# A change to a kernel

A Trainium2 kernel in raw Bass. Each change is traced through the code before it is run; then its result is given, and at the end why.

## The inputs

From the reference program:

~~~python
D_MODEL = 1024
BATCH = 1
SEQ = 512
DEPTH = 1
DEC_BATCH = 8
DEC_SEQ = 16
PAST_LEN = 256
CHUNK = 64
Q_BLOCK = 128
N_HEADS = 8
QK_HEAD_DIM = 64
V_HEAD_DIM = 2 * QK_HEAD_DIM
ATTN_WIDTH = N_HEADS * V_HEAD_DIM
D_RNN = 1024
N_RNN_BLOCKS = 8
RNN_BLOCK = D_RNN // N_RNN_BLOCKS
CONV_WIDTH = 4
RG_C = 8.0
N_GROUPS = 4
EXPERTS_PER_GROUP = 4
N_EXPERTS = N_GROUPS * EXPERTS_PER_GROUP
TOP_K_IN_GROUP = 2
D_EXPERT = 512
N_BRANCHES = 2
EPS = 1e-6
Q_COLS = N_HEADS * 2 * QK_HEAD_DIM
K_COLS = N_HEADS * 2 * QK_HEAD_DIM
V_COLS = ATTN_WIDTH
IN_WIDTH = Q_COLS + K_COLS + V_COLS + 2 * D_RNN + N_BRANCHES * D_MODEL
kernel_name = 'hybrid_diffattn_rglru_hmoe_stream_step'
~~~

The reference program's inputs, by name, type and shape:

~~~text
x_prompt: float32 [1, 512, 1024]
x_sample: float32 [8, 16, 1024]
cache_k: float32 [1, 8, 256, 8, 2, 64]
cache_v: float32 [1, 8, 256, 8, 128]
state_conv: float32 [1, 8, 3, 1024]
state_rnn: float32 [1, 8, 1024]
norm1_g: float32 [1, 1024]
w_in: float32 [1, 1024, 7168]
lambda_q1: float32 [1, 64]
lambda_k1: float32 [1, 64]
lambda_q2: float32 [1, 64]
lambda_k2: float32 [1, 64]
subln_g: float32 [1, 128]
w_attn_proj: float32 [1, 1024, 1024]
conv_w: float32 [1, 4, 1024]
conv_b: float32 [1, 1024]
w_rg_a: float32 [1, 8, 128, 128]
b_rg_a: float32 [1, 1024]
w_rg_i: float32 [1, 8, 128, 128]
b_rg_i: float32 [1, 1024]
rg_lambda: float32 [1, 1024]
w_rnn_proj: float32 [1, 1024, 1024]
b_gate: float32 [1, 2048]
w_out: float32 [1, 1024, 1024]
norm2_g: float32 [1, 1024]
w_group: float32 [1, 1024, 4]
b_group: float32 [1, 4]
w_router: float32 [1, 1024, 16]
b_router: float32 [1, 16]
w1: float32 [1, 16, 1024, 512]
w3: float32 [1, 16, 1024, 512]
w2: float32 [1, 16, 512, 1024]
final_norm_g: float32 [1024]
~~~

## The kernel

This version passes the check below. Parts that the changes do not touch are left out, as marked.

~~~python
from contextlib import ExitStack
import numpy as np
import concourse.bass as bass
from concourse import mybir
F32 = mybir.dt.float32
I32 = mybir.dt.int32
F32R = mybir.dt.float32r
ACT = mybir.ActivationFunctionType
ALU = mybir.AluOpType
AX = mybir.AxisListType
P = 128
D = 1024
KT = D // P
SEQ, NS, DS, PAST = 512, 8, 16, 256
NQ = SEQ // P
TOK = SEQ + NS * DS
TT = TOK // P
# ... lines 18 to 20 left out
NG, EG = 4, 4
NE = NG * EG
FE = 512
# ... lines 24 to 29 left out
NSEL = 2 * TOK
OVMAX = (NSEL - NE) // P
NBLK = NE + OVMAX
CREDIT = 1
GELU_C = float(np.sqrt(2.0 / np.pi))
R_CW, R_CB, R_BA, R_BI, R_LAM, R_GA, R_GR, R_N1 = 0, 4, 5, 6, 7, 8, 9, 10
# ... lines 36 to 43 stand in the diff
    p = np.arange(P)
    c[:, K_ID:K_ID + P] = np.eye(P)
    c[:, K_ONE:K_ONE + P] = 1.0
    c[:, K_TRI:K_TRI + P] = p[:, None] < p[None, :]
# ... lines 48 to 52 left out
    c[0, K_MASKV:K_MASKV + 64] = -BIG
    for g in range(2):
        for r in range(P):
            c[4 * g + b4[r], K_IND + g * P + r] = 1.0
# ... lines 57 to 63 stand in the diff
    def __init__(self, eng, sem, start=0):
        self.eng, self.sem, self.base, self.n = eng, sem, start, 0
    def at(self, base):
        self.base, self.n = base, 0
    def __call__(self, ins):
        self.n += 1
        ins.then_inc(self.sem, 1)
        self.eng.wait_ge(self.sem, self.base + self.n)
def build(nc, A, O):
    top = ExitStack()
    with top:
        def sb(name, shape, dt=F32, ctx=top):
            return ctx.enter_context(nc.sbuf_tensor(name, shape, dt))
        def sem(name):
            return top.enter_context(nc.semaphore(name))
        bank = [top.enter_context(nc.psum_tensor(f"bank{i}", [P, 512], F32)) for i in range(8)]
        cst = sb("cst", [P, NK])
        ident = cst[:, K_ID:K_ID + P]
# ... lines 82 to 84 left out
        subln = sb("subln", [P, 1])
        lam = sb("lam", [P, 8])
# ... lines 87 to 94 stand in the diff
        xh = sb("xh", [P, KT, TOK], F32R, ctx=mid)
        xl = sb("xl", [P, KT, TOK], F32R, ctx=mid)
        st1 = ExitStack()
        xt = sb("xt", [P, TT, D], ctx=st1)
# ... lines 99 to 101 left out
        srow = sb("srow", [32, D], ctx=st1)
        lvec = sb("lvec", [P, 4, DH], ctx=st1)
        ljunk = sb("ljunk", [P, 2, DH], ctx=st1)
        lsum = sb("lsum", [P, 4], ctx=st1)
# ... lines 106 to 115 stand in the diff
        xn_turned, xnT_out, xh_ready = sem("xn_turned"), sem("xnT_out"), sem("xh_ready")
        lam_dots, lam_exps, sp_in, sp_exp = sem("lam_dots"), sem("lam_exps"), sem("sp_in"), sem("sp_exp")
# ... lines 118 to 120 left out
        with nc.Block() as block:
            @block.sync
            def _(sp_):
                sp_.dma_start(cst[:, :], A["shape_constants"]).then_inc(cst_in, 16)
# ... lines 125 to 134 left out
                for i, n in enumerate(("lambda_q1", "lambda_k1", "lambda_q2", "lambda_k2")):
                    sp_.dma_start(lvec[:, i, :], A[n].to_broadcast([P, DH])).then_inc(lam_in, 16)
                sp_.dma_start(subln[:, :], A["subln_g"].rearrange("l d -> d l")).then_inc(lam_in, 16)
                sp_.wait_ge(zidx_set, 1)
                sp_.dma_start(idx_d.rearrange("(b p) o -> b (p o)", p=P), zidx[:, :]).then_inc(idx_zeroed, 16)
                sp_.wait_ge(idx_zeroed, 16)
# ... lines 141 to 154 stand in the diff
                    act.wait_ge(x_in, 16 * TT)
                    nc.scalar.activation(sq1[:, :], xt[:, t, :], ACT.Square, accum_out=ss1[:, 0, t:t + 1]) \
# ... lines 157 to 159 left out
                nc.scalar.activation(ss1[:, 1, :], ss1[:, 0, :], ACT.Sqrt, scale=1.0 / D,
                                     bias=eps_t[:, 0:1]).then_inc(roots1, 1)
                for u in range(2 * TT):
                    act.wait_ge(xnT_out, u + 1)
                    nc.scalar.activation(part(xh, u), part(xnT, u), ACT.Copy).then_inc(xh_ready, 1)
# ... lines 165 to 169 left out
            def _(dve):
                chain = Chain(dve, dve1)
                nc.vector.memset(eps_t[:, :], EPS).then_inc(eps_set, 1)
# ... lines 173 to 221 left out
            def _(pe):
                pe.wait_ge(cst_in, 16)
                pe.wait_ge(rows_in, 16 * 9)
                for k in range(KT):
                    nc.tensor.transpose(bank[0][:, 16 * k:16 * k + NROW], prow[:, k * P:(k + 1) * P],
                                        ident[0:NROW, 0:NROW])
                    last = nc.tensor.transpose(bank[1][:, 32 * k:32 * k + 32], srow[:, k * P:(k + 1) * P],
                                               ident[0:32, 0:32])
                last.then_inc(cols_turned, 1)
                for t in range(TT):
                    pe.wait_ge(xn_ready, t + 1)
                    for half in range(2):
# ... lines 234 to 236 left out
                        for k in range(4):
                            last = nc.tensor.transpose(bank[2 + u % 4][:, k * P:(k + 1) * P],
# ... lines 239 to 246 left out
        raw = [sb(f"raw{i}", [P, KT, P], ctx=st2) for i in range(2)]
# ... lines 248 to 304 left out
        class Step:
            def __init__(self, i, h0, ahead=False):
                self.i, self.h0, self.par, self.h = i, h0, h0 % 2, i * 2 + h0
                self.first, self.last = isinstance(self.h, int) and self.h == 0, isinstance(self.h, int) and self.h == H - 1
                self.units = AHEAD if ahead else LAST if self.last else UNITS
                h = self.h
                self.u0 = 0 if ahead else h * len(UNITS) + len(AHEAD)
                self.a0 = 0 if ahead else h * len(by_act(UNITS)) + len(by_act(AHEAD))
                self.d0 = 0 if ahead else h * len(by_dve(UNITS)) + len(by_dve(AHEAD))
                self.before = [] if ahead else AHEAD if self.first else UNITS
                self.shift = 0 if ahead else len(AHEAD)
# ... lines 316 to 336 left out
        Q, K, V, XR, GR = range(5)
        ORDER = ((K, 0), (V, 0), (Q, 0), (XR, 0), (GR, 0), (K, 1), (V, 1), (Q, 1))
        STEP_ORDER = ((XR, 1, "xr1"), (GR, 1, "gr1"), (K, 2, "kv4"), (V, 2, "kv4"), (Q, 2, "q1"))
        with nc.Block() as block:
# ... lines 341 to 606 left out
            def _(act):
# ... lines 608 to 614 left out
                def turned(S, u, out, n):
                    act.wait_ge(pt_done, S.h * NT + (u + 1))
                    nc.scalar.activation(out, bank[5 + (S.par * NT + u) % 2][:, 0:n], ACT.Copy).then_inc(pt_out, 1)
# ... lines 618 to 631 left out
                def tail(h, par):
                    nc.scalar.activation(ra[:, :], thr[:, :], ACT.Tanh, bias=hcol[par][:, C_SP2:C_SP2 + 1],
                                         scale=hcol[par][:, C_SP2:C_SP2 + 1]).then_inc(decay, 1)
# ... lines 635 to 686 left out
            def _(dve):
                chain = Chain(dve, dve2)
                def row_max(S, u, n):
                    for m in range(2):
                        ins = nc.vector.tensor_reduce(stat[:, u, m:m + 1], bank[3 + m][:, 0:n], AX.X, ALU.max)
# ... lines 692 to 713 left out
                def conv(S):
                    cw = hcol[S.par]
                    xcs = xc[:, SEQ:TOK].rearrange("p (b q) -> p b q", q=DS)
                    for j in range(CW):
# ... lines 718 to 725 left out
                        ins = nc.vector.scalar_tensor_tensor(xcs, spad[:, :, j:j + DS], cw[:, j:j + 1],
# ... lines 727 to 764 left out
                def body(S):
# ... lines 766 to 775 left out
                    for g in range(2):
                        ins = nc.vector.tensor_scalar(selc[:, g, :], cst[:, K_SEL:K_SEL + 64],
# ... lines 778 to 825 left out
                    nc.vector.tensor_tensor(oraw[:, :, :], bank[7][:, :].rearrange("p (t c) -> p t c", c=DV),
                                            stat[:, 1:5, 6:7].to_broadcast([P, NQ, DV]), ALU.mult).then_inc(op_out, 1)
# ... lines 828 to 847 left out
def build_rest(nc, A, O, v):
    top, mid, bank, cst, ident, ones = (v[n] for n in ("top", "mid", "bank", "cst", "ident", "ones"))
    sb, sem, eps_t, pcol, subln = (v[n] for n in ("sb", "sem", "eps_t", "pcol", "subln"))
    xh, xl, yT, on, oTs, stc = (v[n] for n in ("xh", "xl", "yT", "on", "oTs", "stc"))
    xn2_d, idx_d, y_d, xp, xs = (v[n] for n in ("xn2_d", "idx_d", "y_d", "xp", "xs"))
    def sbr(name, shape, ctx, dt=F32):
        return ctx.enter_context(nc.sbuf_tensor(name, shape, dt, side="right"))
# ... lines 855 to 857 left out
    st3 = ExitStack()
# ... lines 859 to 862 left out
    wp = [sb(f"wp{i}", [P, 2, KT, P], ctx=st3) for i in range(2)]
    gcol = [sb(f"gcol{i}", [P, 2], ctx=st3) for i in range(2)]
    tg = sb("tg", [P, 2, TOK], ctx=st3)
    m1 = sb("m1", [P, TOK], ctx=st3)
# ... lines 867 to 872 stand in the diff
    x2_in, wo_in = sem("x2_in"), sem("wo_in")
    at_done, at_out, osq_ready, oms_done = sem("at_done"), sem("at_out"), sem("osq_ready"), sem("oms_done")
# ... lines 875 to 881 left out
    with nc.Block() as block:
        @block.sync
        def _(sp_):
# ... lines 885 to 890 left out
            def load_proj(n, par):
                for j, w in enumerate(("w_attn_proj", "w_rnn_proj")):
                    src = A[w][0].rearrange("(k p) n -> p k n", p=P)[:, :, bass.ds(n * P, P)]
                    sp_.dma_start(wp[par][:, j, :, :], src).then_inc(wp_in[par], 16)
# ... lines 895 to 902 left out
            with sp_.Fori(0, KT // 2 - 1) as i:
                for par in range(2):
# ... lines 905 to 907 left out
                    sp_.wait_ge(merged, CREDIT + i * 2 + (1 + par))
# ... lines 909 to 916 left out
        def _(pe):
# ... lines 918 to 936 left out
            with pe.Fori(0, KT // 2) as i:
                for par in range(2):
                    n = i * 2 + par
                    for j, kind in enumerate(KINDS):
                        if kind[0] == "g":
                            pe.wait_ge(mg_act, CREDIT + n * 4)
                            pe.wait_ge(g_split, n * 2 + (j + 1))
                        else:
                            if kind == "ap":
                                pe.wait_ge(wp_in[par], i * 48 + 48)
                            pe.wait_ge(mg_dve, CREDIT + n * 4)
                        for half in range(2):
                            out, s = bank[2 * j + half][:, 0:HALF], slice(half * HALF, (half + 1) * HALF)
                            for k in range(KT):
                                first, last = k == 0, k == KT - 1
# ... lines 952 to 955 left out
                                else:
                                    mm = nc.tensor.matmul(out, wp[par][:, j - 2, k, :],
                                                          (attnT if kind == "ap" else yT)[:, k, s],
                                                          start=first, stop=last)
                            mm.then_inc(mg_done, 1)
        @block.gpsimd
        def _(pool):
# ... lines 963 to 968 stand in the diff
                nc.gpsimd.tensor_tensor(gh[:, j, :, :], graw[:, j, :, :],
                                        zcol3[:, 0:1].rearrange("p (a b) -> p a b", a=1).to_broadcast([P, KT, P]),
                                        ALU.add).then_inc(g_highs, 1)
                pool.wait_ge(g_highs, n * 2 + (j + 1))
                nc.gpsimd.tensor_tensor(gl[:, j, :, :], graw[:, j, :, :], gh[:, j, :, :].bitcast(F32),
                                        ALU.subtract).then_inc(g_split, 1)
# ... lines 975 to 981 left out
        def _(act):
            for g in range(2):
                act.wait_ge(oms_done, g + 1)
                nc.scalar.activation(tg[:, g, 0:512], bank[g][:, :], ACT.Sqrt, scale=1.0 / DV,
                                     bias=eps_t[:, 0:1]).then_inc(oroot, 1)
            for h in range(H):
                act.wait_ge(at_done, h + 1)
                if h == 0:
                    act.wait_ge(oms_done, 2)
# ... lines 991 to 996 stand in the diff
                    act.wait_ge(wp_in[par], i * 48 + 48)
                    act.wait_ge(merged, CREDIT + n)
                    for j, kind in enumerate(KINDS):
                        for half in range(2):
# ... lines 1001 to 1003 left out
                            nc.scalar.activation(tg[:, j, half * HALF:(half + 1) * HALF],
                                                 bank[2 * j + half][:, 0:HALF], ACT.Tanh,
                                                 bias=gcol[par][:, j:j + 1], scale=0.5).then_inc(mg_act, 1)
        @block.vector
        def _(dve):
# ... lines 1009 to 1021 left out
            with dve.Fori(0, KT // 2) as i:
                for par in range(2):
                    n = i * 2 + par
                    for j, kind in enumerate(KINDS):
                        if kind[0] == "g":
                            continue
                        dst = m1 if kind[0] == "a" else m2
                        for half in range(2):
                            s = slice(half * HALF, (half + 1) * HALF)
                            dve.wait_ge(mg_done, n * NM + (2 * j + half + 1))
                            dve.wait_ge(mg_act, CREDIT + n * 4 + (2 * (j - 2) + half + 1))
# ... lines 1033 to 1035 left out
                    dve.wait_ge(mg_dve, CREDIT + n * 4 + 4)
# ... lines 1037 to 1040 left out
    w13 = [sb(f"w13_{i}", [P, 2, KT, FE]) for i in range(2)]
    w2b = [sb(f"w2_{i}", [P, FE // P, D]) for i in range(2)]
    wgt = sb("wgt", [P, 2, TT])
    slot = sb("slot", [P, 2, TT], I32)
    ovc = sb("ovc", [1, NE], I32)
    ovp = sb("ovp", [1, NE + 1], I32)
    w13_in = [sem(f"w13_in{i}") for i in range(2)]
    w2_in = [sem(f"w2_in{i}") for i in range(2)]
# ... lines 1049 to 1051 left out
    def load13(eng, e, par, s):
        for j, src in enumerate((w1s, w3s)):
            eng.dma_start(w13[par][:, j, :, :], src[bass.ds(e, 1)].rearrange("o p k f -> p (o k) f")).then_inc(s, 16)
    def load2(eng, e, par, s):
        eng.dma_start(w2b[par][:, :, :], w2s[bass.ds(e, 1)].rearrange("o p k n -> p (o k) n")).then_inc(s, 16)
    wo = sbr("wo", [P, KT, D], late)
    st4 = ExitStack()
# ... lines 1059 to 1061 left out
    sq4 = sb("sq4", [P, 512], ctx=st4)
    wr = sb("wr", [P, KT, NG + NE], ctx=st4)
    rb = sb("rb", [P, NG + NE], ctx=st4)
    lg = sb("lg", [P, TT, NG + NE], ctx=st4)
# ... lines 1066 to 1072 stand in the diff
    ss_ready, root4, rec4, xn2_ready = sem("ss_ready"), sem("root4"), sem("rec4"), sem("xn2_ready")
    xn2_stored = [sem(f"xn2_stored{i}") for i in range(2)]
# ... lines 1075 to 1077 left out
    with nc.Block() as block:
        @block.sync
        def _(sp_):
            sp_.dma_start(wo[:, :, :], A["w_out"][0].rearrange("(k p) n -> p k n", p=P)).then_inc(wo_in, 16)
            sp_.dma_start(g2[:, :], A["norm2_g"].to_broadcast([P, D])).then_inc(r_in, 16)
            sp_.dma_start(wr[:, :, 0:NG], A["w_group"][0].rearrange("(k p) n -> p k n", p=P)).then_inc(r_in, 16)
            sp_.dma_start(wr[:, :, NG:], A["w_router"][0].rearrange("(k p) n -> p k n", p=P)).then_inc(r_in, 16)
            sp_.dma_start(rb[:, 0:NG], A["b_group"].to_broadcast([P, NG])).then_inc(r_in, 16)
            sp_.dma_start(rb[:, NG:], A["b_router"].to_broadcast([P, NE])).then_inc(r_in, 16)
# ... lines 1087 to 1089 left out
            for t in range(TT):
                sp_.wait_ge(xn2_ready, t + 1)
                sp_.dma_start(xn2_d[t * P:(t + 1) * P, :], xn2[t % 2][:, :]).then_inc(xn2_stored[t % 2], 16)
# ... lines 1093 to 1144 left out
        def _(act):
            for t in range(TT):
# ... lines 1147 to 1149 left out
                for half in range(2):
                    ins = nc.scalar.activation(sq4[:, :], x2[:, t, half * 512:(half + 1) * 512], ACT.Square,
# ... lines 1152 to 1172 left out
        def _(dve):
# ... lines 1174 to 1194 left out
            def tt(out, a, b, op):
                chain(nc.vector.tensor_tensor(out, a, b, op))
            def ts(out, a, s1, s2, op0, op1=None):
                if op1 is None:
                    chain(nc.vector.tensor_scalar(out, a, s1, None, op0))
                else:
                    chain(nc.vector.tensor_scalar(out, a, s1, s2, op0, op1))
# ... lines 1202 to 1225 left out
            nc.vector.tensor_tensor(col(4), e2, e1, ALU.subtract).then_inc(gl_ready, 1)
            for g in range(NG):
                for k, f in enumerate((f1, f2)):
                    ins = nc.vector.tensor_tensor(oh[:, k, :, g * EG:(g + 1) * EG], f,
# ... lines 1230 to 1240 left out
            cnt, ov, pre, tmp = (ex[:, i, :] for i in range(4))
# ... lines 1242 to 1247 left out
            chain(nc.vector.tensor_copy(a, ov))
            for d in (1, 2, 4, 8):
                chain(nc.vector.tensor_copy(b[:, 0:d], a[:, 0:d]))
                tt(b[:, d:], a[:, d:], a[:, 0:NE - d], ALU.add)
# ... lines 1252 to 1273 stand in the diff
                chain(nc.vector.tensor_copy(slot[:, k, :], sm[:, :, 60 + k]))
            chain(nc.vector.tensor_copy(ovc[:, :], ov[0:1]))
            chain(nc.vector.tensor_copy(ovp[:, 0:NE], pre[0:1]))
            chain(nc.vector.tensor_copy(ovp[:, NE:], incl[0:1, NE - 1:NE]))
            chain(nc.vector.tensor_copy(toki[:, :], cst[:, K_TOK:K_TOK + TT]))
            nc.vector.memset(ex[:, 7, :], 0.0).then_inc(slots_ready, 1)
    st4.close()
# ... lines 1281 to 1520 stand in the diff
    sq6 = sb("sq6", [P, D], ctx=st6)
    yo = [sb(f"yo{i}", [P, D], ctx=st6) for i in range(2)]
# ... lines 1523 to 1596 left out
~~~

## The check

Each version is built for the chip and then run in the instruction-level simulator with its race detector on. The run must end, and the outputs must be finite and agree with the reference within bounds. A version can fail by a data race, a semaphore race, a deadlock, NaN or inf, wrong values, a read of memory that it has not written, or a refusal by the build. The simulator fills memory that was never written with NaN and refuses most reads of bytes that still belong to an earlier tile.

## Change 1, to the kernel above

~~~diff
--- before.py
+++ after.py
@@ -36,8 +36,8 @@
 NROW = 11
 C_SP2 = 11
 NCOL = 12
-K_ID, K_ONE, K_TRI, K_SEL, K_M0, K_M1, K_MASKQ, K_MASKV, K_IND, K_MST, K_EID, K_BLK, K_TOK = (
-    0, 128, 256, 384, 448, 449, 450, 578, 642, 898, 1026, 1042, 1051)
+K_ID, K_ONE, K_TRI, K_SEL, K_M0, K_M1, K_MASKQ, K_MASKV, K_IND, K_MST, K_EID, K_TOK = (
+    0, 128, 256, 384, 448, 449, 450, 578, 642, 898, 1026, 1042)
 NK = K_TOK + TT
 def shape_constants():
     c = np.zeros((P, NK), np.float32)
@@ -57,7 +57,6 @@
     for b in range(NS):
         c[b, K_MST:K_MST + P] = np.where(p // DS == b, 0.0, -BIG)
     c[:, K_EID:K_EID + NE] = np.arange(NE)
-    c[:, K_BLK:K_BLK + OVMAX] = np.arange(OVMAX)
     c[:, K_TOK:K_TOK + TT] = p[:, None] + P * np.arange(TT)
     return c
 class Chain:
@@ -87,8 +86,8 @@
         neglam, msign = lam[:, 0:1], lam[:, 1:2]
         eps_t = sb("eps_t", [P, 1])
         xn2_d = nc.dram_tensor("xn2_scratch", (TOK, D), F32, kind="Internal").ap()
-        idx_d = nc.dram_tensor("block_tokens", (NBLK * P, 1), I32, kind="Internal").ap()
-        y_d = nc.dram_tensor("block_outputs", (NBLK * P, D), F32, kind="Internal").ap()
+        idx_d = nc.dram_tensor("block_tokens", ((NBLK + 3) * P, 1), I32, kind="Internal").ap()
+        y_d = nc.dram_tensor("block_outputs", ((NBLK + 1) * P, D), F32, kind="Internal").ap()
         xp = A["x_prompt"].rearrange("b (t p) d -> p (b t) d", p=P)
         xs = A["x_sample"].rearrange("b s d -> (b s) d")
         mid = ExitStack()
@@ -106,10 +105,8 @@
         sq1 = sb("sq1", [P, D], ctx=st1)
         ss1 = sb("ss1", [P, 2, TT], ctx=st1)
         sp = sb("sp", [P, 6, KT], ctx=st1)
-        zidx = sb("zidx", [NBLK, P], I32, ctx=st1)
+        zidx = sb("zidx", [NBLK + 3, P], I32, ctx=st1)
         cst_in, x_in, rows_in, lam_in = sem("cst_in"), sem("x_in"), sem("rows_in"), sem("lam_in")
-        zero = sb("zero", [P, D], ctx=st1)
-        zero_set, y_zeroed = sem("zero_set"), sem("y_zeroed")
         idx_zeroed, zidx_set = sem("idx_zeroed"), sem("zidx_set")
         eps_set, squares, roots1 = sem("eps_set"), sem("squares"), sem("roots1")
         xn_ready, cols_turned, cols_out = sem("xn_ready"), sem("cols_turned"), sem("cols_out")
@@ -141,14 +138,9 @@
             @block.gpsimd
             def _(pool):
                 nc.gpsimd.memset(zidx[:, :], 0).then_inc(zidx_set, 1)
-                nc.gpsimd.memset(zero[:, :], 0.0).then_inc(zero_set, 1)
-                pool.wait_ge(zero_set, 1)
-                for b in range(NE, NBLK):
-                    pool.dma_start(y_d[b * P:(b + 1) * P, :], zero[:, :]).then_inc(y_zeroed, 16)
                 for u in range(2 * TT):
                     pool.wait_ge(xh_ready, u + 1)
                     nc.gpsimd.tensor_tensor(part(xl, u), part(xnT, u), part(xh, u).bitcast(F32), ALU.subtract)
-                pool.wait_ge(y_zeroed, 16 * OVMAX)
             @block.scalar
             def _(act):
                 for t in range(TT):
@@ -867,6 +859,8 @@
     m2 = sb("m2", [P, TOK], ctx=st3)
     srow2 = sb("srow2", [36, D], ctx=st3)
     zcol3 = sb("zcol3", [P, 1], ctx=st3)
+    zero = sb("zero", [P, D], ctx=st3)
+    zero_set, y_zeroed = sem("zero_set"), sem("y_zeroed")
     graw_in = [sem(f"graw_in{i}") for i in range(2)]
     wp_in = [sem(f"wp_in{i}") for i in range(2)]
     g_highs, g_split, zcol3_set = sem("g_highs"), sem("g_split"), sem("zcol3_set")
@@ -963,6 +957,7 @@
             for s in (mg_act, mg_dve, merged):
                 pool.sem_inc(s, CREDIT)
             nc.gpsimd.memset(zcol3[:, :], 0.0).then_inc(zcol3_set, 1)
+            nc.gpsimd.memset(zero[:, :], 0.0).then_inc(zero_set, 1)
             pool.wait_ge(zcol3_set, 1)
             def split_gate(n, j):
                 pool.wait_ge(graw_in[j], n * 16 + 16)
@@ -991,6 +986,10 @@
                 nc.scalar.activation(attnT[:, h, 0:SEQ], bank[4 + h % 4][:, :], ACT.Copy,
                                      scale=subln[:, 0:1]).then_inc(at_out, 1)
             act.wait_ge(os_norm, 2)
+            act.wait_ge(zero_set, 1)
+            for b in range(NE + 1, NBLK + 1):
+                act.dma_start(y_d[b * P:(b + 1) * P, :], zero[:, :]).then_inc(y_zeroed, 16)
+            act.wait_ge(y_zeroed, 16 * OVMAX)
             with act.Fori(0, KT // 2) as i:
                 for par in range(2):
                     n = i * 2 + par
@@ -1066,7 +1065,7 @@
     ss4 = sb("ss4", [P, 4, TT], ctx=st4)
     sm = sb("sm", [P, TT, 64], ctx=st4)
     oh = sb("oh", [P, 3, TT, NE], ctx=st4)
-    rk = sb("rk", [P, 3, TT, NE], ctx=st4)
+    rk = sb("rk", [P, 2, TT, NE], ctx=st4)
     ex = sb("ex", [P, 8, NE], ctx=st4)
     toki = sb("toki", [P, TT], I32, ctx=st4)
     r_in, mo_done, x2_ready = sem("r_in"), sem("mo_done"), sem("x2_ready")
@@ -1252,22 +1251,11 @@
                 a, b = b, a
             tt(pre, a, ov, ALU.subtract)
             incl = a
-            r, q, z = rk[:, 0, :, :], rk[:, 1, :, :], rk[:, 2, :, :]
+            r, z = rk[:, 0, :, :], rk[:, 1, :, :]
             chain(nc.vector.tensor_copy(r, bank[7][:, 0:TT * NE].rearrange("p (t e) -> p t e", e=NE)))
-            ts(q, r, float(P), None, ALU.is_ge)
-            for j in range(2, TT):
-                ts(z, r, float(j * P), None, ALU.is_ge)
-                tt(q, q, z, ALU.add)
-            chain(nc.vector.scalar_tensor_tensor(r, q, -float(P), r, ALU.mult, ALU.add))
-            ts(z, q, 0.0, None, ALU.is_gt)
-            ts(tmp, pre, float(NE - 1), None, ALU.add)
-            tt(tmp, tmp, cst[:, K_EID:K_EID + NE], ALU.subtract)
-            def per_expert(x):
-                return x.rearrange("p (o e) -> p o e", o=1).to_broadcast([P, TT, NE])
-            tt(q, q, per_expert(tmp), ALU.add)
-            tt(q, q, z, ALU.mult)
-            tt(q, q, per_expert(cst[:, K_EID:K_EID + NE]), ALU.add)
-            chain(nc.vector.scalar_tensor_tensor(r, q, float(P), r, ALU.mult, ALU.add))
+            tt(tmp, pre, cst[:, K_EID:K_EID + NE], ALU.add)
+            ts(tmp, tmp, float(P), float(P), ALU.mult, ALU.add)
+            tt(r, r, tmp.rearrange("p (o e) -> p o e", o=1).to_broadcast([P, TT, NE]), ALU.add)
             for k in range(2):
                 tt(z, r, oh[:, k, :, :], ALU.mult)
                 chain(nc.vector.tensor_reduce(col(60 + k), z, AX.X, ALU.add))
@@ -1281,240 +1269,278 @@
     late.close()
     gf = sb("gf", [P, D])
     st5 = ExitStack()
-    gf_in = sem("gf_in")
-    passed = sem("passed")
-    held = [sem("held_ex"), sem("held_ov")]
-    gate_set = sem("gate_set")
-    gate = sb("gate", [P, 4], ctx=st5)
-    class Blocks:
-        def __init__(self, tag, pars):
-            self.pars = pars
-            self.idx = [sb(f"{tag}_idx{i}", [P, 1], I32, ctx=st5) for i in range(pars)]
-            self.xg = [sbr(f"{tag}_xg{i}", [P, D], st5) for i in range(pars)]
-            self.xeT = [sbr(f"{tag}_xeT{i}", [P, KT, P], st5) for i in range(pars)]
-            self.th = sbr(f"{tag}_th", [P, FE], st5)
-            self.gg = [sbr(f"{tag}_gg{i}", [P, FE], st5) for i in range(pars)]
-            self.hT = sbr(f"{tag}_hT", [P, FE], st5)
-            self.y = [sbr(f"{tag}_y{i}", [P, D], st5) for i in range(pars)]
-            self.idx_in = [sem(f"{tag}_idx_in{i}") for i in range(pars)]
-            self.xg_in = [sem(f"{tag}_xg_in{i}") for i in range(pars)]
-            self.y_stored = [sem(f"{tag}_y_stored{i}") for i in range(pars)]
-            self.xt_done = sem(f"{tag}_xt_done")
-            self.xt_act = sem(f"{tag}_xt_act")
-            self.xt_dve = sem(f"{tag}_xt_dve")
-            self.h_done = sem(f"{tag}_h_done")
-            self.th_ready = sem(f"{tag}_th_ready")
-            self.s_ready = sem(f"{tag}_s_ready")
-            self.gg_ready = sem(f"{tag}_gg_ready")
-            self.ht_done = sem(f"{tag}_ht_done")
-            self.ht_out = sem(f"{tag}_ht_out")
-            self.y_done = sem(f"{tag}_y_done")
-            self.y_act = sem(f"{tag}_y_act")
-            self.y_dve = sem(f"{tag}_y_dve")
-    M, V = Blocks("ex", 2), Blocks("ov", 1)
-    def pe_turn(pe, S, e, i, par):
-        pe.wait_ge(S.xg_in[par], i * 16 + 16)
-        pe.wait_ge(S.xt_act, CREDIT + e)
-        pe.wait_ge(S.xt_dve, CREDIT + e)
-        for half in range(2):
-            for k in range(4):
-                c = (4 * half + k) * P
-                mm = nc.tensor.transpose(bank[half][:, k * P:(k + 1) * P], S.xg[par][:, c:c + P], ident)
-        mm.then_inc(S.xt_done, 1)
-    def pe_up(pe, S, e, i, par, wp):
-        pe.wait_ge(S.gg_ready, CREDIT + e)
-        pe.wait_ge(S.xt_act, CREDIT + e + 1)
-        pe.wait_ge(S.xt_dve, CREDIT + e + 1)
-        for j in range(2):
-            for k in range(KT):
-                mm = nc.tensor.matmul(bank[2 + j][:, :], S.xeT[par][:, k, :], w13[wp][:, j, k, :],
-                                      start=(k == 0), stop=(k == KT - 1))
-        mm.then_inc(S.h_done, 1)
-    def pe_turn_h(pe, S, e, par):
-        pe.wait_ge(S.gg_ready, CREDIT + e + 1)
-        for k in range(FE // P):
-            mm = nc.tensor.transpose(bank[4][:, k * P:(k + 1) * P], S.gg[par][:, k * P:(k + 1) * P], ident)
-        mm.then_inc(S.ht_done, 1)
-    def pe_down(pe, S, e, wp):
-        pe.wait_ge(S.y_act, CREDIT + e)
-        pe.wait_ge(S.y_dve, CREDIT + e)
-        pe.wait_ge(S.ht_out, e + 1)
-        for half in range(2):
-            for k in range(FE // P):
-                mm = nc.tensor.matmul(bank[5 + half][:, :], S.hT[:, k * P:(k + 1) * P],
-                                      w2b[wp][:, k, half * 512:(half + 1) * 512],
-                                      start=(k == 0), stop=(k == FE // P - 1))
-        mm.then_inc(S.y_done, 1)
-    def act_up(act, S, e, par):
-        act.wait_ge(S.xt_done, CREDIT + e + 1)
-        nc.scalar.activation(S.xeT[par][:, 0:4, :].rearrange("p k q -> p (k q)"), bank[0][:, :], ACT.Copy) \
-            .then_inc(S.xt_act, 1)
-        act.wait_ge(S.h_done, e + 1)
-        act.wait_ge(S.s_ready, CREDIT + e)
-        nc.scalar.activation(S.th[:, :], bank[2][:, :], ACT.Tanh, scale=0.5).then_inc(S.th_ready, 1)
-    def act_down(act, S, e, i, par, row0):
-        act.wait_ge(S.ht_done, e + 1)
-        nc.scalar.activation(S.hT[:, :], bank[4][:, :], ACT.Copy).then_inc(S.ht_out, 1)
-        act.wait_ge(S.y_stored[par], CREDIT + i * 16)
-        act.wait_ge(S.y_done, CREDIT + e + 1)
-        nc.scalar.activation(S.y[par][:, 0:512], bank[5][:, :], ACT.Copy).then_inc(S.y_act, 1)
-        act.wait_ge(S.y_act, CREDIT + e + 1)
-        act.wait_ge(S.y_dve, CREDIT + e + 1)
-        act.dma_start(y_d[bass.ds(row0, P), :], S.y[par][:, :]).then_inc(S.y_stored[par], 16)
-    def dve_up(dve, S, e, par):
-        dve.wait_ge(S.xt_done, CREDIT + e + 1)
-        nc.vector.tensor_copy(S.xeT[par][:, 4:8, :].rearrange("p k q -> p (k q)"), bank[1][:, :]) \
-            .then_inc(S.xt_dve, 1)
-        dve.wait_ge(S.th_ready, e + 1)
-        nc.vector.scalar_tensor_tensor(S.gg[par][:, :], S.th[:, :], 1.0, bank[2][:, :], ALU.add, ALU.mult) \
-            .then_inc(S.s_ready, 1)
-        dve.wait_ge(S.s_ready, CREDIT + e + 1)
-        nc.vector.scalar_tensor_tensor(S.gg[par][:, :], S.gg[par][:, :], 0.5, bank[3][:, :], ALU.mult, ALU.mult) \
-            .then_inc(S.gg_ready, 1)
-    def dve_down(dve, S, e, i, par):
-        dve.wait_ge(S.y_stored[par], CREDIT + i * 16)
-        dve.wait_ge(S.y_done, CREDIT + e + 1)
-        nc.vector.tensor_copy(S.y[par][:, 512:D], bank[6][:, :]).then_inc(S.y_dve, 1)
-    def each_overflow(eng, e, step):
-        n = eng.value_load(ovc[0:1, bass.ds(e, 1)], min_val=0, max_val=TT - 1)
-        with eng.If(n > 0):
-            first = eng.value_load(ovp[0:1, bass.ds(e, 1)], min_val=0, max_val=OVMAX - 1)
-            end = eng.value_load(ovp[0:1, bass.ds(e + 1, 1)], min_val=0, max_val=OVMAX)
-            with eng.Fori(first, end) as j:
-                step(j)
-    def all_overflow(eng):
-        return eng.value_load(ovp[0:1, NE:NE + 1], min_val=0, max_val=OVMAX)
+    UPC, DNC = KT, FE // P
+    NCH = UPC + DNC
+    RING5 = 4
+    assert UPC % RING5 == 0 and NCH % RING5 == 0
+    PER_DVE, PER_POOL = NCH // RING5 * (RING5 - 1), NCH // RING5
+    UP_DVE, UP_POOL = UPC // RING5 * (RING5 - 1), UPC // RING5
+    idx = sb("idx", [P, 1], I32, ctx=st5)
+    xg = sb("xg", [P, D], ctx=st5)
+    xeh = sb("xeh", [P, KT, P], F32R, ctx=st5)
+    xel = sb("xel", [P, KT, P], F32R, ctx=st5)
+    th = sb("th", [P, FE], ctx=st5)
+    gg = sb("gg", [P, FE], ctx=st5)
+    hTh = sb("hTh", [P, FE], F32R, ctx=st5)
+    hTl = sb("hTl", [P, FE], F32R, ctx=st5)
+    yb = sb("yb", [P, D], ctx=st5)
+    ch = sb("ch", [P, RING5, 2, 512], F32R, ctx=st5)
+    cl = sb("cl", [P, RING5, 2, 512], F32R, ctx=st5)
+    gate = sb("gate", [P, 3], ctx=st5)
+    gf_in, idx_in, xg_in, y_stored = sem("gf_in"), sem("idx_in"), sem("xg_in"), sem("y_stored")
+    xt_done, xt_high, xt_low = sem("xt_done"), sem("xt_high"), sem("xt_low")
+    used, ch_high, ch_low_dve, ch_low_pool = sem("used"), sem("ch_high"), sem("ch_low_dve"), sem("ch_low_pool")
+    th_ready, s_ready, gg_ready = sem("th_ready"), sem("s_ready"), sem("gg_ready")
+    ht_done, ht_high, ht_low = sem("ht_done"), sem("ht_high"), sem("ht_low")
+    y_act, y_dve, held, gate_set = sem("y_act"), sem("y_dve"), sem("held"), sem("gate_set")
+    class Turn:
+        def __init__(self, b, up, down):
+            self.b, self.up, self.down = b, up, down
+            if down is None:
+                self.n, self.nd, self.np = 0, 0, 0
+            elif up is None:
+                self.n, self.nd, self.np = b * NCH - NCH, b * PER_DVE - PER_DVE, b * PER_POOL - PER_POOL
+            else:
+                self.n = b * NCH - DNC
+                self.nd, self.np = b * PER_DVE - (PER_DVE - UP_DVE), b * PER_POOL - (PER_POOL - UP_POOL)
+        def raw(self, c):
+            if c < UPC:
+                return w13[self.up[0]][:, :, c, :]
+            return w2b[self.down[0]][:, c - UPC, :].rearrange("p (j n) -> p j n", j=2)
+        def high(self, eng, c):
+            eng.wait_ge(ch_high, self.n + (c + 1))
+        def low(self, eng, c):
+            if c % RING5 == RING5 - 1:
+                eng.wait_ge(ch_low_pool, self.np + (c // RING5 + 1))
+            else:
+                eng.wait_ge(ch_low_dve, self.nd + (c // RING5 * (RING5 - 1) + c % RING5 + 1))
+        def outputs_made(self, eng):
+            eng.wait_ge(used, self.b * NCH - DNC)
+    def each_block(eng, step, last):
+        def count(row, e, top_):
+            return eng.value_load(row[0:1, bass.ds(e, 1)], min_val=0, max_val=top_)
+        def expert(e, up, down):
+            if down is None:
+                step(Turn(0, up, None))
+            else:
+                step(Turn(count(ovp, e, OVMAX) + e, up, down))
+            n = count(ovc, e, TT - 1)
+            with eng.If(n > 0):
+                with eng.Fori(count(ovp, e, OVMAX - 1), count(ovp, e + 1, OVMAX)) as j:
+                    step(Turn(j + (e + 1), up, up))
+        expert(0, (0, 1), None)
+        with eng.Fori(0, NE // 2 - 1) as i:
+            expert(i * 2 + 1, (1, i + 1), (0, i + 1))
+            expert(i * 2 + 2, (0, i + 2), (1, i + 1))
+        expert(NE - 1, (1, NE // 2), (0, NE // 2))
+        last(Turn(count(ovp, NE, OVMAX) + NE, None, (1, NE // 2)))
     with nc.Block() as block:
         @block.sync
         def _(sp_):
-            def load_idx(row0, dst, s):
-                sp_.dma_start(dst[:, :], idx_d[bass.ds(row0, P), :]).then_inc(s, 16)
-            def load_overflow_idx(j):
-                sp_.wait_ge(V.xt_done, CREDIT + j)
-                load_idx(j * P + NE * P, V.idx[0], V.idx_in[0])
-            for e in range(2):
-                load_idx(e * P, M.idx[e], M.idx_in[e])
+            sp_.dma_start(idx[:, :], idx_d[P:2 * P, :]).then_inc(idx_in, 16)
             sp_.dma_start(gf[:, :], A["final_norm_g"].rearrange("(o d) -> o d", o=1).to_broadcast([P, D])) \
                 .then_inc(gf_in, 16)
-            each_overflow(sp_, 0, load_overflow_idx)
             with sp_.Fori(0, NE // 2 - 1) as i:
                 for par in range(2):
                     e = i * 2 + (2 + par)
-                    sp_.wait_ge(M.xg_in[par], i * 16 + 16)
-                    load_idx(e * P, M.idx[par], M.idx_in[par])
-                    each_overflow(sp_, i * 2 + (1 + par), load_overflow_idx)
-                    sp_.wait_ge(passed, i * 2 + (1 + par))
+                    b = sp_.value_load(ovp[0:1, bass.ds(e - 1, 1)], min_val=0, max_val=OVMAX) + (i * 2 + par)
+                    sp_.wait_ge(used, b * NCH + UPC)
                     load13(sp_, e, par, w13_in[par])
-                    sp_.wait_ge(M.y_done, CREDIT + i * 2 + (1 + par))
+                    sp_.wait_ge(used, b * NCH + (UPC + NCH))
                     load2(sp_, e, par, w2_in[par])
-            each_overflow(sp_, NE - 1, load_overflow_idx)
         @block.gpsimd
         def _(pool):
-            for S in (M, V):
-                for s in (S.xt_act, S.xt_dve, S.gg_ready, S.s_ready, S.y_act, S.y_dve, S.xt_done, S.y_done,
-                          *S.y_stored):
-                    pool.sem_inc(s, CREDIT)
-            for s in held:
+            for s in (y_stored, held):
                 pool.sem_inc(s, CREDIT)
             nc.gpsimd.memset(gate[:, 0:1], 0.0).then_inc(gate_set, 1)
             pool.wait_ge(gate_set, 1)
-            def gather(S, par):
-                pool.indirect_dma_start(S.xg[par][:, :], None, xn2_d,
-                                        bass.IndirectOffsetOnAxis(ap=S.idx[par][:, 0:1], axis=0)) \
-                    .then_inc(S.xg_in[par], 16)
-            def hold_waits(s, n):
-                pool.wait_ge(held[s], CREDIT + n)
-                nc.gpsimd.tensor_tensor(gate[:, s + 1:s + 2], gate[:, 0:1], gate[:, 0:1], ALU.add) \
-                    .then_inc(held[s], 1)
-            def gather_overflow(j):
-                pool.wait_ge(V.xt_done, CREDIT + j)
-                pool.wait_ge(V.idx_in[0], j * 16 + 16)
-                hold_waits(1, j)
-                gather(V, 0)
-            for e in range(2):
-                pool.wait_ge(M.idx_in[e], 16)
-                gather(M, e)
-            with pool.Fori(0, NE // 2 - 1) as i:
-                for par in range(2):
-                    each_overflow(pool, i * 2 + par, gather_overflow)
-                    pool.wait_ge(M.xt_done, CREDIT + i * 2 + (1 + par))
-                    pool.wait_ge(M.idx_in[par], i * 16 + 32)
-                    hold_waits(0, i * 2 + par)
-                    gather(M, par)
-            for e in (NE - 2, NE - 1):
-                each_overflow(pool, e, gather_overflow)
+            def gather(b):
+                if not isinstance(b, int) or b > 0:
+                    pool.wait_ge(xt_done, b)
+                pool.wait_ge(idx_in, b * 16 + 16)
+                if not isinstance(b, int):
+                    hold(b - 3)
+                pool.indirect_dma_start(xg[:, :], None, xn2_d, bass.IndirectOffsetOnAxis(ap=idx[:, 0:1], axis=0)) \
+                    .then_inc(xg_in, 16)
+            def hold(n):
+                pool.wait_ge(held, n + CREDIT)
+                nc.gpsimd.tensor_tensor(gate[:, 1:2], gate[:, 0:1], gate[:, 0:1], ALU.add).then_inc(held, 1)
+            def low(S, c):
+                S.high(pool, c)
+                nc.gpsimd.tensor_tensor(cl[:, c % RING5, :, :], S.raw(c), ch[:, c % RING5, :, :].bitcast(F32),
+                                        ALU.subtract).then_inc(ch_low_pool, 1)
+            def step(S):
+                for c in range(RING5 - 1, UPC if S.down is None else NCH, RING5):
+                    low(S, c)
+                gather(S.b + 2)
+            def last(S):
+                low(S, NCH - 1)
+                pool.wait_ge(xg_in, S.b * 16 + 32)
+                hold(S.b - 1)
+            gather(0)
+            gather(1)
+            each_block(pool, step, last)
         @block.tensor
         def _(pe):
-            def up(e, i, par):
-                pe_turn(pe, M, e, i, par)
-                pe.wait_ge(w13_in[par], i * 32 + 32)
-                pe_up(pe, M, e, i, par, par)
-                def overflow(j):
-                    pe.wait_ge(w2_in[par], i * 16 + 16)
-                    pe.wait_ge(M.gg_ready, CREDIT + e + 1)
-                    pe.wait_ge(M.y_act, e - 1 + CREDIT)
-                    pe.wait_ge(M.y_dve, e - 1 + CREDIT)
-                    pe_turn(pe, V, j, j, 0)
-                    pe_up(pe, V, j, j, 0, par)
-                    pe_turn_h(pe, V, j, 0)
-                    pe_down(pe, V, j, par)
-                    pe.wait_ge(V.y_act, CREDIT + j + 1)
-                    pe.wait_ge(V.y_dve, CREDIT + j + 1)
-                each_overflow(pe, e, overflow)
-                nc.tensor.matmul(bank[7][:, 0:2], ident, cst[:, 0:2], start=True, stop=True).then_inc(passed, 1)
-            def down(e, i, par):
-                pe_turn_h(pe, M, e, par)
-                pe.wait_ge(w2_in[par], i * 16 + 16)
-                pe_down(pe, M, e, par)
-            up(0, 0, 0)
-            up(1, 0, 1)
-            down(0, 0, 0)
-            with pe.Fori(1, NE // 2) as i:
-                up(i * 2, i, 0)
-                down(i * 2 - 1, i - 1, 1)
-                up(i * 2 + 1, i, 1)
-                down(i * 2, i, 0)
-            down(NE - 1, NE // 2 - 1, 1)
+            def chunk(S, c):
+                S.low(pe, c)
+                first, end = c in (0, UPC), c in (UPC - 1, NCH - 1)
+                k = c if c < UPC else c - UPC
+                ah, al = (xeh[:, k, :], xel[:, k, :]) if c < UPC else \
+                    (hTh[:, k * P:(k + 1) * P], hTl[:, k * P:(k + 1) * P])
+                for j in range(2):
+                    out = bank[(2 if c < UPC else 5) + j][:, :]
+                    high, low = ch[:, c % RING5, j, :], cl[:, c % RING5, j, :]
+                    nc.tensor.matmul(out, ah, high, start=first, stop=False)
+                    nc.tensor.matmul(out, ah, low, start=False, stop=False)
+                    mm = nc.tensor.matmul(out, al, high, start=False, stop=end)
+                mm.then_inc(used, 1)
+            def turn_tokens(b):
+                pe.wait_ge(xg_in, b * 16 + 16)
+                if not isinstance(b, int) or b > 0:
+                    pe.wait_ge(xt_high, b)
+                    pe.wait_ge(xt_low, b)
+                for k in range(KT):
+                    mm = nc.tensor.transpose(bank[k // 4][:, k % 4 * P:(k % 4 + 1) * P], xg[:, k * P:(k + 1) * P],
+                                             ident)
+                mm.then_inc(xt_done, 1)
+            def turn_hidden():
+                for k in range(DNC):
+                    mm = nc.tensor.transpose(bank[4][:, k * P:(k + 1) * P], gg[:, k * P:(k + 1) * P], ident)
+                mm.then_inc(ht_done, 1)
+            def down(S):
+                pe.wait_ge(y_act, S.b)
+                pe.wait_ge(y_dve, S.b)
+                pe.wait_ge(ht_high, S.b)
+                pe.wait_ge(ht_low, S.b)
+                for c in range(UPC, NCH):
+                    chunk(S, c)
+            def step(S):
+                if S.down is not None:
+                    pe.wait_ge(gg_ready, S.b)
+                pe.wait_ge(xt_high, S.b + 1)
+                pe.wait_ge(xt_low, S.b + 1)
+                for c in range(UPC):
+                    if c == UPC // 2 and S.down is not None:
+                        turn_hidden()
+                    chunk(S, c)
+                turn_tokens(S.b + 1)
+                if S.down is not None:
+                    down(S)
+            def last(S):
+                pe.wait_ge(gg_ready, S.b)
+                turn_hidden()
+                down(S)
+            for half in range(2):
+                nc.tensor.matmul(bank[5 + half][:, :], ident, cst[:, 0:512], start=True, stop=True)
+            turn_tokens(0)
+            each_block(pe, step, last)
         @block.scalar
         def _(act):
-            def up(e, par):
-                act_up(act, M, e, par)
-                def overflow(j):
-                    act_up(act, V, j, 0)
-                    act_down(act, V, j, j, 0, j * P + NE * P)
-                each_overflow(act, e, overflow)
-            up(0, 0)
-            up(1, 1)
-            act_down(act, M, 0, 0, 0, 0)
-            with act.Fori(1, NE // 2) as i:
-                up(i * 2, 0)
-                act_down(act, M, i * 2 - 1, i - 1, 1, i * (2 * P) - P)
-                up(i * 2 + 1, 1)
-                act_down(act, M, i * 2, i, 0, i * (2 * P))
-            act_down(act, M, NE - 1, NE // 2 - 1, 1, (NE - 1) * P)
-            for s in M.y_stored:
-                act.wait_ge(s, CREDIT + 16 * (NE // 2))
-            n = all_overflow(act)
-            with act.If(n > 0):
-                act.wait_ge(V.y_stored[0], CREDIT + n * 16)
-                nc.scalar.activation(gate[:, 3:4], eps_t[:, 0:1], ACT.Copy)
+            def high(S, c):
+                if c == 0:
+                    act.wait_ge(w13_in[S.up[0]], S.up[1] * 32)
+                if c == UPC:
+                    act.wait_ge(w2_in[S.down[0]], S.down[1] * 16)
+                if S.down is not None or c >= RING5:
+                    act.wait_ge(used, S.n + (c - RING5 + 1))
+                nc.scalar.activation(ch[:, c % RING5, :, :], S.raw(c), ACT.Copy).then_inc(ch_high, 1)
+            def turned(b):
+                act.wait_ge(xt_done, b + 1)
+                for half in range(2):
+                    ins = nc.scalar.activation(xeh[:, 4 * half:4 * half + 4, :].rearrange("p k q -> p (k q)"),
+                                               bank[half][:, :], ACT.Copy)
+                ins.then_inc(xt_high, 1)
+                act.dma_start(idx[:, :], idx_d[bass.ds((b + 2) * P, P), :]).then_inc(idx_in, 16)
+            def outputs(S, final=False):
+                n = S.b + 1 if final else S.b
+                act.wait_ge(y_stored, n * 16 + (CREDIT - 16))
+                act.wait_ge(used, S.b * NCH if final else n * NCH - DNC)
+                nc.scalar.activation(yb[:, 0:512], bank[5][:, :], ACT.Copy).then_inc(y_act, 1)
+            def store(S, final=False):
+                n = S.b + 1 if final else S.b
+                act.wait_ge(y_act, n)
+                act.wait_ge(y_dve, n)
+                act.dma_start(y_d[bass.ds((n - 1) * P, P), :], yb[:, :]).then_inc(y_stored, 16)
+            def hidden(S):
+                act.wait_ge(ht_done, S.b)
+                nc.scalar.activation(hTh[:, :], bank[4][:, :], ACT.Copy).then_inc(ht_high, 1)
+            def step(S):
+                for c in range(UPC):
+                    if c == RING5 - 1 and S.down is not None:
+                        outputs(S)
+                    high(S, c)
+                    if c == RING5 + 1 and S.down is not None:
+                        store(S)
+                if S.down is not None:
+                    hidden(S)
+                    for c in range(UPC, NCH):
+                        high(S, c)
+                turned(S.b + 1)
+                if S.down is not None:
+                    act.wait_ge(s_ready, S.b)
+                nc.scalar.activation(th[:, :], bank[2][:, :], ACT.Tanh, scale=0.5).then_inc(th_ready, 1)
+            def last(S):
+                outputs(S)
+                store(S)
+                hidden(S)
+                for c in range(UPC, NCH):
+                    high(S, c)
+                outputs(S, True)
+                store(S, True)
+                act.wait_ge(y_stored, S.b * 16 + (CREDIT + 16))
+                nc.scalar.activation(gate[:, 2:3], eps_t[:, 0:1], ACT.Copy)
+            turned(0)
+            each_block(act, step, last)
         @block.vector
         def _(dve):
-            def up(e, par):
-                dve_up(dve, M, e, par)
-                def overflow(j):
-                    dve_up(dve, V, j, 0)
-                    dve_down(dve, V, j, j, 0)
-                each_overflow(dve, e, overflow)
-            up(0, 0)
-            up(1, 1)
-            dve_down(dve, M, 0, 0, 0)
-            with dve.Fori(1, NE // 2) as i:
-                up(i * 2, 0)
-                dve_down(dve, M, i * 2 - 1, i - 1, 1)
-                up(i * 2 + 1, 1)
-                dve_down(dve, M, i * 2, i, 0)
-            dve_down(dve, M, NE - 1, NE // 2 - 1, 1)
+            def low(S, c):
+                S.high(dve, c)
+                nc.vector.tensor_tensor(cl[:, c % RING5, :, :], S.raw(c), ch[:, c % RING5, :, :].bitcast(F32),
+                                        ALU.subtract).then_inc(ch_low_dve, 1)
+            def turned(b):
+                dve.wait_ge(xt_high, b + 1)
+                for half in range(2):
+                    s = slice(4 * half, 4 * half + 4)
+                    ins = nc.vector.tensor_tensor(xel[:, s, :].rearrange("p k q -> p (k q)"), bank[half][:, :],
+                                                  xeh[:, s, :].bitcast(F32).rearrange("p k q -> p (k q)"),
+                                                  ALU.subtract)
+                ins.then_inc(xt_low, 1)
+            def outputs(S, final=False):
+                n = S.b + 1 if final else S.b
+                dve.wait_ge(y_stored, n * 16 + (CREDIT - 16))
+                dve.wait_ge(used, S.b * NCH if final else n * NCH - DNC)
+                nc.vector.tensor_copy(yb[:, 512:D], bank[6][:, :]).then_inc(y_dve, 1)
+            def hidden(S):
+                dve.wait_ge(ht_high, S.b)
+                nc.vector.tensor_tensor(hTl[:, :], bank[4][:, :], hTh[:, :].bitcast(F32), ALU.subtract) \
+                    .then_inc(ht_low, 1)
+            def step(S):
+                for c in range(UPC):
+                    if c % RING5 < RING5 - 1:
+                        low(S, c)
+                    elif c < RING5 and S.down is not None:
+                        outputs(S)
+                if S.down is not None:
+                    hidden(S)
+                    for c in range(UPC, NCH):
+                        if c % RING5 < RING5 - 1:
+                            low(S, c)
+                turned(S.b + 1)
+                dve.wait_ge(th_ready, S.b + 1)
+                nc.vector.scalar_tensor_tensor(gg[:, :], th[:, :], 1.0, bank[2][:, :], ALU.add, ALU.mult) \
+                    .then_inc(s_ready, 1)
+                dve.wait_ge(s_ready, S.b + 1)
+                nc.vector.scalar_tensor_tensor(gg[:, :], gg[:, :], 0.5, bank[3][:, :], ALU.mult, ALU.mult) \
+                    .then_inc(gg_ready, 1)
+            def last(S):
+                outputs(S)
+                hidden(S)
+                for c in range(UPC, NCH - 1):
+                    low(S, c)
+                outputs(S, True)
+            turned(0)
+            each_block(dve, step, last)
     st5.close()
     st6 = ExitStack()
     yg = [sb(f"yg{i}", [P, 2, D], ctx=st6) for i in range(2)]
~~~

### Trace

1. Hunks in order.
   - Constants: K_BLK goes, and K_TOK moves to 1042.
   - `idx_d` grows to 28 blocks of 128 rows, `y_d` to 26, `zidx` to [28,128] (NBLK = 25).
   - `zero`, `zero_set`, `y_zeroed` move from st1 to st3. GpSimd sets `zero`; ScalarE's queue stores it to blocks 17..25.
   - `rk` shrinks to two planes, and slot arithmetic is rewritten.
   - The expert stage is replaced: one block per turn, weights split high/low through 4-slot rings `ch`/`cl`, banks 0 to 6, and new semaphores.

2. Constants. `NK = K_TOK + TT` and `shape_constants` follow each other, and the BLK fill is removed. Whether an unprinted line still names K_BLK cannot be seen.

3. Zero store. `zero_set` is incremented by the memset, and ScalarE waits for 1 before the DMAs. `range(NE + 1, NBLK + 1)` gives 17..25, nine DMAs, and the wait is 16*9. The memset sits near the head of GpSimd's stream and waits for nothing from ScalarE, so there is no cycle. Later stores to these rows are in another Block.

4. Slots. `tmp = (pre + e)*128 + 128`, then rank is added. Expert e starts at block pre[e]+e+1 and owns 1+ov[e] blocks, so blocks are contiguous from 1. Block 0 is unused. `z` is now plane 1 of `rk` and is written before it is read. `q` has no use left in the printed lines.

5. Does turn b meet block b+1? SP loads `idx_d[P:2 * P]` for gather 0. `turned(b)` loads rows (b+2)*128, used by gather b+1. So gather b takes block b+1. A step with value b computes up for turn b and down for turn b-1, and `outputs` copies and `store` stores what the previous step's down made, turn b-2, at row (n-1)*128 = (b-1)*128. That is block b-1, which matches. At b=1 row 0 gets the finite product from the two opening matmuls, so banks 5 and 6 are written before being read.

6. Bounds. The largest step is b=24: pre 9 + 15, or j=8 plus 16. `turned(25)` loads block 27, the last of 28. `last` has b at most 25 and stores block 25 of 26. The old `load_overflow_idx` over the same `Fori` bounds had j=8 ending exactly at its limit, so the loop variable's range fits. Surplus gathers read zeroed indices, token 0.

7. Counts of `used`. Step 0 gives 8; each later step gives 12, so step b starts at 12b-4. `self.n = b*NCH - DNC` agrees (b=1: 8; b=2: 20; b=24: 284). `last` uses 12b-12 with c from 8, so again 12b-4. DVE lows: 6 then 9 each, start 9b-3, matching `nd`; pool: 2 then 3, start 3b-1, matching `np`. For `last`, c=8 on DVE gives 9b-9+7 = 9b-2, the next one; c=11 on pool gives 3b-3+3 = 3b, also the next.

8. Ring reuse. All step lengths are multiples of 4, so slot c%4 is the global chunk modulo 4. `high` waits `used >= n+c-3`, which means the chunk four earlier is finished. That chunk waited on its low, so DVE's or pool's read of `ch` is finished too. `cl` is written after `ch_high`, so it has the same cover. The Trainium skill's TensorE page states that matmuls complete in program order, so the increment on the last of six covers all six.

9. Weight reload. SP's b is ovp[e-1]+e-2, the last turn of expert e-2. The wait is 12b+8: for b=0, after all eight ups; for b≥1, after step b's downs. Those reads of `w13[par]` are then finished by all three readers. `load2` waits 12b+20, the end of step b+1, where the down of turn b runs. ScalarE waits `up[1]*32` and `down[1]*16`: expert 0 uses 32, expert 15 uses 256, with w2 at 128. Nothing in expert e-1's first step needs expert e's load, so there is no cycle.

10. Tokens. Gather b waits `xt_done` b, so `xg` is free, and `idx_in` 16b+16. Does the idx reload overtake a gather? `turned(b)` waits `xt_done` b+1, which follows `xg_in` for gather b, so the index has been read. SP's first increment precedes ScalarE's by the same chain. `held`: the first register value is gather 3, hold(0), waiting 1; each adds one; `last` at b=25 waits 25 after 24 holds. Its `xg_in` wait is 432, which equals 27 gathers.

11. Banks 0/1 and `xeh`/`xel`. `turn_tokens(b+1)` follows the ups and waits `xt_high` and `xt_low` at b+1. ScalarE overwrites `xeh` after `xt_done` b+2, behind the ups that read it. DVE reads the banks after `xt_high`, so the two engines do not meet there; its two-input subtract has only one PSUM operand.

12. Banks 2/3, `th`, `gg`. Tanh comes after `turned(b+1)`, hence after the ups. DVE waits `th_ready`, then `s_ready`. The next step's chunk 0 waits `gg_ready` b+1, so neither bank is restarted while it is read. Is `gg` overwritten before its transpose? DVE's write follows `xt_high` b+2, which follows `turn_hidden` in the same step. `th` is covered by `s_ready`.

13. Bank 4 and `hTh`/`hTl`. The transpose of step b follows the previous down, which waited `ht_high` and `ht_low`. ScalarE's rewrite waits `ht_done`, behind the matmuls that read `hTh`; DVE waits `ht_high`. The transposes between up chunks 3 and 4 touch only bank 4, so the PSUM page's warning on `first_mm` clearing another group does not reach banks 2 and 3.

14. Banks 5/6 and `yb`. `outputs` waits `used >= 12b-4`, and PE's down waits `y_act` and `y_dve` at b. `y_stored`: b=1 waits 1 (the credit), b=2 waits 17, final waits 16(b+1)-15. Only one store is in flight, so partial DMA counts cannot mislead. The last wait, 16b+17, equals all b+1 stores plus the credit.

15. Could the engines lock? In step b, ScalarE's `outputs` before chunk 3 needs only step b-1's downs. Its `store` after chunk 5 needs DVE's output, which follows lows 0..2. `hidden` follows high 7, needing PE through chunk 3; PE then transposes `gg` before chunk 4, already ready. High 11 needs chunk 7 used, whose low is pool's and waits only for high 7. `turn_tokens(b+1)` needs gather b+1, issued in the preceding step (or at the start). Pool's gather b+2 comes after its low 11. In `last`, PE, ScalarE, DVE and pool follow the same order with chunks 8..11.

16. Operands. f32r weights meet f32r tokens in every split matmul; the three products cover high*high, high*low and low*high. GpSimd touches only SBUF. ScalarE's first-half copies are covered by the increment on the second, the engine being strict FIFO by the PSUM page.

17. Space. Stage tiles go from about 50 KiB to 57 KiB beside 100 KiB of weights and `gf`; st3 gains 4 KiB. The residents' total cannot be formed from the printed lines.

18. Weighing. No fault was found. The riskiest new access is the overwrite of ring slots by ScalarE, closed by `act.wait_ge(used, S.n + (c - RING5 + 1))`. Remaining doubt lies in space, unprinted uses of removed names, and register expressions. The forecast is that the version passes.

Verdict before the run: it passes the check (chance of passing: 77 in 100).

### Result

The version passed the check.

## Why change 1 passed

A near version deadlocked:

~~~text
DeadlockException: Deadlock detected!
simulate(): machine quiescent with 7 timeline(s) still parked — deadlock:
  The program has branches, so an instruction said to be still to come may never run.
  Core 0: DVE is stuck at I-8739 (TensorCopy, kernel.py:1506): used (Sem208) is 240 and must be >= 248. PE I-5902 (Matmult, kernel.py:1389) would have added 1, but PE has gone past it and it hasn't run.
  Core 0: ACT is stuck at I-8003 (Activation, kernel.py:1452): used (Sem208) is 240 and must be >= 248. PE I-5902 (Matmult, kernel.py:1389) would have added 1, but PE has gone past it and it hasn't run.
[cut]
~~~

From that version to this one:

~~~diff
--- before.py
+++ after.py
@@ -860,4 +860,6 @@
     srow2 = sb("srow2", [36, D], ctx=st3)
     zcol3 = sb("zcol3", [P, 1], ctx=st3)
+    zero = sb("zero", [P, D], ctx=st3)
+    zero_set, y_zeroed = sem("zero_set"), sem("y_zeroed")
     graw_in = [sem(f"graw_in{i}") for i in range(2)]
     wp_in = [sem(f"wp_in{i}") for i in range(2)]
@@ -956,4 +958,5 @@
                 pool.sem_inc(s, CREDIT)
             nc.gpsimd.memset(zcol3[:, :], 0.0).then_inc(zcol3_set, 1)
+            nc.gpsimd.memset(zero[:, :], 0.0).then_inc(zero_set, 1)
             pool.wait_ge(zcol3_set, 1)
             def split_gate(n, j):
@@ -984,4 +987,8 @@
                                      scale=subln[:, 0:1]).then_inc(at_out, 1)
             act.wait_ge(os_norm, 2)
+            act.wait_ge(zero_set, 1)
+            for b in range(NE + 1, NBLK + 1):
+                act.dma_start(y_d[b * P:(b + 1) * P, :], zero[:, :]).then_inc(y_zeroed, 16)
+            act.wait_ge(y_zeroed, 16 * OVMAX)
             with act.Fori(0, KT // 2) as i:
                 for par in range(2):
@@ -1449,5 +1456,5 @@
                 n = S.b + 1 if final else S.b
                 act.wait_ge(y_stored, n * 16 + (CREDIT - 16))
-                act.wait_ge(used, n * NCH - DNC)
+                act.wait_ge(used, S.b * NCH if final else n * NCH - DNC)
                 nc.scalar.activation(yb[:, 0:512], bank[5][:, :], ACT.Copy).then_inc(y_act, 1)
             def store(S, final=False):
@@ -1503,5 +1510,5 @@
                 n = S.b + 1 if final else S.b
                 dve.wait_ge(y_stored, n * 16 + (CREDIT - 16))
-                dve.wait_ge(used, n * NCH - DNC)
+                dve.wait_ge(used, S.b * NCH if final else n * NCH - DNC)
                 nc.vector.tensor_copy(yb[:, 512:D], bank[6][:, :]).then_inc(y_dve, 1)
             def hidden(S):
~~~

The easiest place to break is the close of the expert stage, where `last` has downs but no ups. By the code, step 0 adds 8 to `used` and each later step adds 12, so `last(S)` starts at 12b-4. Its four down chunks bring the total to 12b, and nothing increments it afterwards.

The first `outputs(S)` in `last` waits 12b-4, for the earlier downs. `outputs(S, True)` must wait for the four new ones. `act.wait_ge(used, S.b * NCH if final else n * NCH - DNC)`, and the same line on `dve`, ask for exactly 12b.

The near version used `n * NCH - DNC` there too. With n = b+1 that is 12b+8, eight ups that `last` never runs. The message fits b = 20: `used` "is 240 and must be >= 248", that is 12*20 against 12*20+8. DVE's TensorCopy and ACT's Activation are the two copies in `outputs`. The named PE Matmult I-5902 is likely one on a branch not taken; the message says that "PE has gone past it and it hasn't run".

The deciding rule comes from the code: a wait must not exceed the sum of increments that will run. The pass is the simulator's; a chip run is not run.

The trace in hindsight. Step 7 supplied the counts, but the deciding wait was not closed. Step 14 says "`outputs` waits `used >= 12b-4`": true for the ordinary call, while the final call waits 12b. Recounted, 12b-4 plus four chunks is 12b, so it is met.

Step 15, "needs only step b-1's downs", is false: `outputs` also waits `y_stored` at 16b-15, the earlier b-1 stores plus the credit.

Step 16, "GpSimd touches only SBUF", is false: its gather reads `xn2_d` in DRAM; its compute operands are in SBUF.

Step 17, "57 KiB", is false: the tiles sum to 56 KiB plus 16 bytes.

The result settles the doubts about space, removed names in left-out lines and register expressions for the build. Step 2 rested on left-out lines.

To carry over. When a pipelined loop counts progress on one running semaphore, recount the waits in the drain step against the increments that step really makes: a formula that assumes the next turn's work has no one to meet it there.
